# A change to a kernel

A Trainium2 kernel in Tile. Each change is traced through the code before it is run; then its result is given, and at the end why.

## The inputs

From the reference program:

~~~python
D_MODEL = 1024
BATCH = 1
SEQ = 256
DEPTH = 2
EPS = 1e-6
HEAD_DIM = 64
ATTN_Q_HEADS = 8
ATTN_KV_HEADS = 2
ATTN_GROUP = ATTN_Q_HEADS // ATTN_KV_HEADS
ATTN_WIDTH = ATTN_Q_HEADS * HEAD_DIM
KV_WIDTH = ATTN_KV_HEADS * HEAD_DIM
WINDOW = 128
ATTN_BLOCK = WINDOW
ROPE_THETA = 10000.0
SSM_HEADS = 8
SSM_HEAD_DIM = 64
SSM_WIDTH = SSM_HEADS * SSM_HEAD_DIM
SSM_GROUPS = 2
SSM_HEADS_PER_GROUP = SSM_HEADS // SSM_GROUPS
SSM_STATE = 128
CONV_WIDTH = 4
CONV_CH = SSM_WIDTH + 2 * SSM_GROUPS * SSM_STATE
CHUNK = 128
MIX_WIDTH = ATTN_WIDTH + SSM_WIDTH
IN_WIDTH = ATTN_WIDTH + 2 * KV_WIDTH + SSM_WIDTH + CONV_CH + SSM_HEADS
IN_SPLITS = [ATTN_WIDTH,
             ATTN_WIDTH + KV_WIDTH,
             ATTN_WIDTH + 2 * KV_WIDTH,
             ATTN_WIDTH + 2 * KV_WIDTH + SSM_WIDTH,
             ATTN_WIDTH + 2 * KV_WIDTH + SSM_WIDTH + CONV_CH]
FFN_DIM = 2816
N_EXPERTS = 8
TOP_K = 2
EXPERT_DIM = 3584
MOE_BLOCK = 256
N_DENSE = (DEPTH + 1) // 2
~~~

The reference program's inputs, by name, type and shape:

~~~text
x: float32 [1, 256, 1024]
c: float32 [1, 1024]
positions: int32 [1, 256]
ada_w: float32 [2, 1024, 6144]
ada_b: float32 [2, 6144]
norm_mix_g: float32 [2, 1024]
norm_ffn_g: float32 [2, 1024]
w_in: float32 [2, 1024, 2312]
w_out: float32 [2, 1024, 1024]
attn_sinks: float32 [2, 8]
conv_w: float32 [2, 4, 1024]
conv_b: float32 [2, 1024]
dt_bias: float32 [2, 8]
a_log: float32 [2, 8]
d_skip: float32 [2, 8]
ssm_norm_g: float32 [2, 512]
ffn_w_gate: float32 [1, 1024, 2816]
ffn_w_up: float32 [1, 1024, 2816]
ffn_w_down: float32 [1, 2816, 1024]
router_w: float32 [1, 1024, 8]
moe_w_gate: float32 [1, 8, 1024, 3584]
moe_w_up: float32 [1, 8, 1024, 3584]
moe_w_down: float32 [1, 8, 3584, 1024]
final_norm_g: float32 [1024]
~~~

## The kernel

This version passes the check below. Parts that the changes do not touch are left out, as marked.

~~~python
import numpy as np
from contextlib import ExitStack
import concourse.bass as bass
import concourse.tile as tile
from concourse import mybir
F32 = mybir.dt.float32
F32R = mybir.dt.float32r
I32 = mybir.dt.int32
U32 = mybir.dt.uint32
AF = mybir.ActivationFunctionType
OP = mybir.AluOpType
AX = mybir.AxisListType
P = 128
D = 1024
KT = D // P
T = 256
DEPTH = 2
EPS = 1e-6
IN_W = 2312
FFN = 2816
NE = 8
ED = 3584
CAP = P
NEG = -1.0e30
RAW = 2080
RAW_BUFS = 8
SPLIT_BUFS = 5
LOOK = 2
DT_Y = 2
# ... lines 30 to 38 stand in the diff
    left = 2.0 * np.pi
    parts = []
    for bits in (9, 11, 11):
        e = np.floor(np.log2(left))
        q = 2.0 ** (e - bits + 1)
        v = np.floor(left / q) * q
        parts.append(float(v))
        left -= v
    parts.append(float(np.float32(left)))
    return parts
class Weight:
    def __init__(self, parts, nk, width):
        self.parts, self.half, self.width = parts, nk // 2, width
    def _at(self, which, k):
        t = self.parts[k // self.half][which]
        o = (k % self.half) * self.width
        return t[:, o:o + self.width]
    def hi(self, k, a=0, b=None):
# ... lines 57 to 59 left out
class Stream:
    def __init__(self, nc, raw_pool, split_pool, units):
        self.nc, self.raw_pool, self.split_pool, self.units = nc, raw_pool, split_pool, units
        self.loaded = 0
        self.held = 0
        self.spare = []
        self.borrowed = {}
        self.tiles = {}
        self.parts = {}
        self.next = 0
        self.split_to = 0
        self.split_unit = None
        self.split_half = 0
        self.split_count = 0
        self.used_count = 0
    def pump(self):
        while self.loaded < len(self.units):
# ... lines 77 to 88 left out
    def load(self, j, parts):
        base = 0
        loads = self.units[j]["loads"]
        if callable(loads):
            loads = loads()
        for t in parts:
# ... lines 95 to 110 left out
        self.tiles[j] = parts
    def lend(self, limit, parts):
        self.spare.append((limit, parts))
        self.pump()
# ... lines 115 to 122 left out
    def _split(self):
        if self.split_unit is None:
            j = self.split_to
            while j < len(self.units) and self.units[j]["kind"] != "w":
                j += 1
            if j not in self.tiles:
                return False
            self.split_unit, self.split_half = j, 0
            self.parts[j] = []
        nc, j = self.nc, self.split_unit
        h = self.units[j]["n"] // 2
        a = h * self.split_half
        hi = self.split_pool.tile([P, RAW // 2], F32R, name="hi")
        lo = self.split_pool.tile([P, RAW // 2], F32R, name="lo")
        for o, t in self.view(j, a, a + h):
            w = t.shape[-1]
            self.last_hi = nc.scalar.activation(hi[:, o:o + w], t, AF.Copy).ins
            self.last_lo = nc.vector.tensor_tensor(lo[:, o:o + w], t, hi[:, o:o + w].bitcast(F32), op=OP.subtract).ins
        self.parts[j].append((hi, lo))
        self.split_half += 1
        self.split_count += 1
        if self.split_half == 2:
# ... lines 145 to 152 stand in the diff
        u = self.units[j]
        assert u["kind"] == "w" and u["tag"] == tag, (u["tag"], tag)
        self.next += 1
        while j not in self.parts or len(self.parts[j]) < 2:
            assert self._split()
        return Weight(self.parts.pop(j), nk, u["n"] // nk)
    def used(self):
        self.used_count += 1
        self.prime()
    def take_m(self, tag):
        j = self.next
        u = self.units[j]
        assert u["kind"] == "m" and u["tag"] == tag and j in self.tiles, (u["tag"], tag)
        self.next += 1
        return j
# ... lines 168 to 174 left out
    def take_raw(self, tag):
        j = self.next
        u = self.units[j]
        assert u["kind"] == "raw" and u["tag"] == tag, (u["tag"], tag)
        self.next += 1
        return j, self.tiles[j][0]
    def release(self, j):
        if j in self.borrowed:
            self.spare.append(self.borrowed.pop(j))
# ... lines 184 to 186 left out
def trunk(ctx, tc, x, c, positions, ada_w, ada_b, norm_mix_g, norm_ffn_g, w_in, w_out, attn_sinks,
          conv_w, conv_b, dt_bias, a_log, d_skip, ssm_norm_g, ffn_w_gate, ffn_w_up, ffn_w_down,
          router_w, moe_w_gate, moe_w_up, moe_w_down, final_norm_g, inv_freq, out, dbg=None):
    nc = tc.nc
    V, A, G, PE = nc.vector, nc.scalar, nc.gpsimd, nc.tensor
    const = ctx.enter_context(tc.tile_pool(name="const", bufs=1))
    raw_pool = ctx.enter_context(tc.tile_pool(name="raws", bufs=RAW_BUFS))
    split_pool = ctx.enter_context(tc.tile_pool(name="splits", bufs=SPLIT_BUFS))
    act = ctx.enter_context(tc.tile_pool(name="act", bufs=1))
    psum = ctx.enter_context(tc.tile_pool(name="psum", bufs=1, space=bass.MemoryType.PSUM))
    def ps(tag):
        return psum.tile([P, 512], F32, name="ps_" + tag, tag=tag, bufs={"w": 3, "m": 3, "d": 1, "a": 1}[tag])
    def bcast_rows(src, n, off=0):
        return bass.AP(tensor=src.tensor, offset=src.offset + off, ap=[[0, P], [1, n]])
    units = []
    def add_w(tag, loads, n):
        units.append(dict(kind="w", tag=tag, loads=loads, n=n))
    def add_cols(tag, w2d, c0, width):
        for kh in range(2):
            src = w2d[kh * 512:(kh + 1) * 512, c0:c0 + width].rearrange("(k p) f -> p k f", p=P)
            add_w(tag, [(0, 4 * width, src)], 4 * width)
    def add_rows(tag, w2d, r0, nrow):
        src = w2d[r0:r0 + nrow * P, :].rearrange("(k p) f -> p k f", p=P)
        add_w(tag, [(0, nrow * D, src)], nrow * D)
    def add_ada(l, g, k):
        units.append(dict(kind="raw", tag=("ada", l, g, k), n=2048,
# ... lines 213 to 216 left out
    def win_units(l):
        out_ = []
        for tag, c0, width in WIN:
            if width == 256:
                src = w_in[l, :, c0:c0 + width].rearrange("(k p) f -> p k f", p=P)
                out_.append(lambda s=src, t=tag: add_w((t, l), [(0, 8 * 256, s)], 8 * 256))
            else:
                for kh in range(2):
                    src = w_in[l, kh * 512:(kh + 1) * 512, c0:c0 + width].rearrange("(k p) f -> p k f", p=P)
                    out_.append(lambda s=src, t=tag, w=width: add_w((t, l), [(0, 4 * w, s)], 4 * w))
        return out_
    def ffn_units():
        out_ = []
        def add_d(r0):
            src = ffn_w_down[0, r0:r0 + 256, :].rearrange("(k p) f -> p k f", p=P)
            out_.append(lambda s=src: add_w(("d", "ffn"), [(0, 2048, s)], 2048))
        for c0 in range(0, FFN, 256):
            for wt, tag in ((ffn_w_gate[0], "g"), (ffn_w_up[0], "u")):
                src = wt[:, c0:c0 + 256].rearrange("(k p) f -> p k f", p=P)
                out_.append(lambda s=src, t=tag: add_w((t, "ffn"), [(0, 2048, s)], 2048))
            if c0:
                add_d(c0 - 256)
        add_d(FFN - 256)
        return out_
    def add_ada_half(l, part, k2):
        src = ada_w[l, k2 * 2 * P:(k2 + 1) * 2 * P, 4096 + part * D:4096 + (part + 1) * D].rearrange("(k p) f -> p k f", p=P)
        units.append(dict(kind="raw", tag=("adah", l, part, k2), n=2048, loads=[(0, 2048, src)]))
# ... lines 244 to 247 left out
    def add_first(half, k2):
        rows = ada_w[0, k2 * 2 * P:(k2 + 1) * 2 * P, :]
        units.append(dict(kind="raw", tag=("first", half, k2), n=2048, loads=[
            (i * D, (i + 1) * D, rows[:, i * D + half * 512:i * D + half * 512 + 512].rearrange("(k p) f -> p k f", p=P))
# ... lines 252 to 257 left out
    for i, j in enumerate(FIRST):
        win0[j]()
        for k2 in FIRST_FILL.get(i, ()):
            add_first(1, k2)
        for _ in range(FILL[i]):
# ... lines 263 to 273 left out
    for i, f in enumerate(ffn_units()):
        f()
        for _ in range(ada_at[i]):
# ... lines 277 to 284 left out
    kinds = "HLHLHLHL"
    expert_at = {0: 0}
    half = P // 2
    chunks = [(c0, min(1024, ED - c0)) for c0 in range(0, ED, 1024)]
    LAST = len(chunks) - 1
    def add_m(tag, w4d, p, r0, rows, c0, width):
        def loads():
            e = expert_at[p]
            if isinstance(e, int):
                src = w4d[0, e, r0:r0 + rows, c0:c0 + width].rearrange("(k p) f -> p k f", p=P)
            else:
                src = w4d[0, bass.ds(e, 1), r0:r0 + rows, c0:c0 + width].rearrange("e (k p) f -> p (e k) f", p=P)
            return [(0, 2048, src)]
        units.append(dict(kind="w" if kinds[p] == "H" else "m", tag=(tag, p), loads=loads, n=2048))
    def add_down(p, ch):
# ... lines 300 to 316 stand in the diff
    G.iota(jp, pattern=[[1, P]], base=0, channel_multiplier=-1, allow_small_or_imprecise_dtypes=True)
    iota_t = const.tile([P, T], F32)
    G.iota(iota_t, pattern=[[1, T]], base=1, channel_multiplier=0, allow_small_or_imprecise_dtypes=True)
    ident = const.tile([P, P], F32)
    V.tensor_scalar(ident, jp, 0.0, None, op0=OP.is_equal)
    rank_at = const.tile([P, NE], F32)
    G.iota(rank_at, pattern=[[1, NE // 2], [NE // 2, 2]], base=0, channel_multiplier=0, allow_small_or_imprecise_dtypes=True)
    pick8 = const.tile([P, NE], F32)
    V.tensor_reduce(pick8, ident.rearrange("p (i c) -> p c i", i=4)[:, 0:NE, :], axis=AX.X, op=OP.add)
    tri = const.tile([P, P], F32)
    V.tensor_scalar(tri, jp, 0.0, None, op0=OP.is_ge)
    BF = mybir.dt.bfloat16
    before = const.tile([P, P], BF)
    V.tensor_scalar(before, jp, 0.0, None, op0=OP.is_gt)
    masks = act.tile([P, 2, 2 * T], BF, name="masks", tag="masks")
# ... lines 332 to 352 left out
    crow = act.tile([P, D], F32, name="crow", tag="misc")[0:8, 0:P]
    nc.scalar.dma_start(crow, bass.AP(tensor=c.tensor, offset=c.offset, ap=[[P, 8], [1, P]]))
    xtok = act.tile([P, 2, D], F32, name="xtok", tag="A8")
# ... lines 356 to 368 left out
    V.scalar_tensor_tensor(ct, cth, 1.0, ct, op0=OP.add, op1=OP.mult)
    total = act.tile([P, 2], F32, name="total", tag="ftot")
    for b in range(2):
        junk = act.tile([P, D], F32, name="junk", tag="adar")
        started = A.activation(junk, xtok[:, b, :], AF.Square, accum_out=total[:, b:b + 1])
    with tc.issue_after(started.ins):
# ... lines 375 to 382 left out
        for i, t in enumerate((attn_sinks, dt_bias, a_log, d_skip)):
# ... lines 384 to 411 left out
        V.tensor_scalar(half, half, 0.5, None, op0=OP.mult)
# ... lines 413 to 415 left out
    def angles():
# ... lines 417 to 419 left out
        tmp = act.tile([P, 8, 2, 32], F32, name="tmp", tag="rm", bufs=2)
# ... lines 421 to 444 left out
    def first_step(half, k2):
# ... lines 446 to 449 left out
        for k in range(2):
            for i in range(2):
                q = k * 2 + i
                PE.matmul(p[32 * q:32 * q + 32, :], ct[:, k2 * 2 + k:k2 * 2 + k + 1].to_broadcast([P, 32]),
                          t[:, i * D + k * 512:i * D + (k + 1) * 512], start=(k2 == 0), stop=(k2 == 3))
        S.release(j)
        if k2 == 3:
            ada_ps[1] = act.tile([P, D], F32, name="adar", tag="adar")[:, 0:512]
# ... lines 458 to 469 left out
    def ada_late(l, g, k):
        j, t = S.take_raw(("ada", l, g, k))
        if k == 0:
            ada_acc[g] = act.tile([P, 2048], F32, name="adacc", tag=("A8", "B8", "xbc")[g])
# ... lines 474 to 482 left out
    def half_late(l, part, k2):
        j, t = S.take_raw(("adah", l, part, k2))
        if k2 == 0:
            ada_acc[3] = act.tile([P, D], F32, name="adacc", tag="cx")
        acc = ada_acc[3]
        for k in range(2):
            kk = k2 * 2 + k
            tk = t[:, k * D:(k + 1) * D]
# ... lines 491 to 496 left out
        if k2 == 3:
# ... lines 498 to 500 left out
            r = act.tile([P, D], F32, name="adar", tag="adar")
# ... lines 502 to 509 left out
    def ada_out(l, g, p):
        r = act.tile([P, D], F32, name="adar", tag="adar")[:, 0:512]
# ... lines 512 to 518 left out
    def ada_half(l, part, k2):
# ... lines 520 to 523 left out
        for k in range(2):
            kk = k2 * 2 + k
            for i in range(2):
                q = k * 2 + i
                PE.matmul(p[32 * q:32 * q + 32, :], ct[:, kk:kk + 1].to_broadcast([P, 32]),
                          t[:, k * D + i * 512:k * D + (i + 1) * 512], start=(k2 == 0), stop=(k2 == 3))
        S.release(j)
        if k2 == 3:
            r = act.tile([P, D], F32, name="adar", tag="adar")[:, 0:512]
# ... lines 533 to 543 left out
    def rsqrt(ss, scale, n, tag):
# ... lines 545 to 554 left out
        for _ in range(3):
# ... lines 556 to 560 left out
    class Norm:
        def __init__(self, total=None):
            self.p, self.total = None, total
        def add(self, k):
            if self.p is None:
# ... lines 566 to 570 left out
        def rstd(self):
            if self.total is not None:
                return rsqrt(self.total, 1.0 / D, 2, "n")
# ... lines 574 to 578 left out
            return rsqrt(p2[:, 0:2], 1.0 / D, 2, "n")
# ... lines 580 to 595 left out
        hi, lo = h
# ... lines 597 to 608 left out
    def spawn(gen):
        chains.append([gen, 0])
    def tick(n=1):
        for _ in range(n):
            for ch in list(chains):
# ... lines 614 to 616 left out
                try:
                    w_ = next(ch[0])
# ... lines 619 to 621 left out
    def drain():
        while chains:
# ... lines 624 to 629 left out
    def feat_half(l, h, tag, banks, kh, mid=None, late=None):
        hi, lo = h
        w = S.take((tag, l), 4)
        for hf in range(2):
            ks = (2 * hf, 2 * hf + 1)
            if len(banks) == 3:
                for k in ks:
                    kk_ = kh * 4 + k
                    mm3(banks[2][0:8, 0:T], w.hi(k, 512, 520), w.lo(k, 512, 520), hi[:, kk_, :], lo[:, kk_, :],
                        kk_ == 0, kk_ == KT - 1)
            for i in range(4):
                b = banks[i // 2][:, (i % 2) * T:(i % 2 + 1) * T]
# ... lines 642 to 654 left out
    def feat_tile(l, h, tag):
        banks = [ps("w"), ps("w")] + [ps("m")] * (tag == "bc")
        for kh in range(2):
            feat_half(l, h, tag, banks, kh)
        return banks
    def tok_tile(l, h, tag, width):
        hi, lo = h
        bs = [ps("w"), ps("w")]
        nk = 2048 // width
        for kh in range(KT // nk):
            w = S.take((tag, l), nk)
            for hf in range(2):
                for b in range(2):
                    for k in range(hf * nk // 2, (hf + 1) * nk // 2):
                        kk_ = kh * nk + k
                        mm3(bs[b][:, 0:width], hi[:, kk_, b * P:(b + 1) * P], lo[:, kk_, b * P:(b + 1) * P],
# ... lines 671 to 681 left out
    def mixer(l, h, second=None, third=None):
        xbc = act.tile([P, 8, T], F32, name="xbc", tag="xbc")
# ... lines 684 to 693 left out
        qT = xbc[:, 0:4, :]
# ... lines 695 to 707 left out
        def rope(src, nh, b, dst):
            n = nh * 64
            m1 = act.tile([P, 512], F32, name="rm1", tag="rm", bufs=2)
            m2 = act.tile([P, 512], F32, name="rm2", tag="rm", bufs=2)
# ... lines 712 to 739 left out
        def attn_scores(n, hf):
# ... lines 741 to 743 left out
            banks = [ps("m"), ps("m")]
            for bk in banks:
                PE.matmul(bk, identb, (amask2 if n else amask4).rearrange("p a b -> p (a b)"), start=True, stop=False,
                          skip_group_check=True)
            for j in range(nh):
                i = hf * 2 + j if n else j
                for g, bk in enumerate(banks):
# ... lines 751 to 754 left out
            for g, bk in enumerate(banks):
                spawn(attn_unit(n, g, hf, bk))
        def attn_unit(n, g, hf, bk):
# ... lines 758 to 781 left out
            nb = 2 if n else 1
            for kb in range(nb):
# ... lines 784 to 787 left out
            pt = act.tile([P, nb, nh, P], F32, name="pt", tag="pt", bufs=2)
# ... lines 789 to 791 left out
            for j in range(nh):
                o_ = av[64 * (j % 2):64 * (j % 2) + 64, (j // 2) * P:(j // 2 + 1) * P]
                for kb in range(nb):
                    PE.matmul(o_, vtok[:, kb, g * 64:(g + 1) * 64], pt[:, kb, j, :], start=(kb == 0), stop=(kb == nb - 1))
# ... lines 796 to 800 left out
        def q_chain(bsq):
# ... lines 802 to 815 left out
            for i, u in enumerate(units_s):
# ... lines 817 to 827 left out
        def conv(b0, b1, base):
            for i in range(4):
# ... lines 830 to 833 left out
                acc = xbc[:, ci, :]
                A.activation(acc, src, AF.Identity, scale=cw[3], bias=cb)
                for s_ in (1, 2, 3):
                    V.scalar_tensor_tensor(acc[:, s_:], src[:, :T - s_], cw[3 - s_], acc[:, s_:], op0=OP.mult, op1=OP.add)
            yield 1
            for i in range(base, base + 4, 2):
                th = act.tile([P, 512], F32, name="th", tag="rm", bufs=2)
                xv = xbc[:, i:i + 2, :].rearrange("p i t -> p (i t)")
# ... lines 842 to 846 left out
        def wait_for(*keys):
            while not all(k in ready for k in keys):
                yield 1
        def dt_chain(bx):
            v_, e_, u_, s_, q_, _ = (dv[:, i, :] for i in range(6))
# ... lines 852 to 859 left out
            V.scalar_tensor_tensor(u_, v_, -1.0, v_, op0=OP.mult, op1=OP.min)
            A.activation(e_, u_, AF.Exp)
            yield 1
            V.tensor_scalar(u_, e_, 2.0, None, op0=OP.add)
            V.reciprocal(u_, u_)
            V.tensor_tensor(s_, e_, u_, op=OP.mult)
            V.tensor_tensor(u_, s_, s_, op=OP.mult)
            V.tensor_scalar(q_, u_, 1.0 / 17, None, op0=OP.mult)
            for dd in (15, 13, 11, 9, 7, 5, 3):
                V.scalar_tensor_tensor(q_, q_, 1.0 / dd, u_, op0=OP.add, op1=OP.mult)
            V.scalar_tensor_tensor(q_, q_, 1.0, s_, op0=OP.add, op1=OP.mult)
# ... lines 871 to 887 left out
        def bc_chain(b0, b1):
# ... lines 889 to 891 left out
            for ch in range(2):
                for g in range(2):
                    i = ch * 2 + g
                    PE.matmul(cb_ps[:, i * P:(i + 1) * P], xbc[:, 4 + g, ch * P:(ch + 1) * P],
                              xbc[:, 6 + g, ch * P:(ch + 1) * P], start=True, stop=True)
# ... lines 897 to 900 left out
            for g in range(2):
                PE.transpose(bt_ps[:, g * P:(g + 1) * P], xbc[:, 4 + g, 0:P], ident)
# ... lines 903 to 926 left out
        def x_chain(b0, b1):
# ... lines 928 to 931 left out
            for b in range(2):
                p = ps("m")
                for i in range(4):
                    PE.transpose(p[:, i * P:(i + 1) * P], xbc[:, i, b * P:(b + 1) * P], ident)
# ... lines 936 to 949 left out
            for ch in range(2):
# ... lines 951 to 956 left out
                if ch == 1:
                    yoff = ps("m")
                    for g in range(2):
                        PE.matmul(yoff[:, g * 256:(g + 1) * 256], xbc[:, 6 + g, P:T], hp[:, g * 256:(g + 1) * 256],
# ... lines 961 to 963 left out
                if ch == 1:
                    t_ = act.tile([P, 512], F32, name="yo", tag="rm", bufs=2)
# ... lines 966 to 996 left out
        if l == 0:
            S.prime()
# ... lines 999 to 1010 left out
        else:
            S.prime()
# ... lines 1013 to 1030 left out
        mixed.extend((mhi, mlo))
        ready.add("win")
        return mhi, mlo, ready
    def out_proj(l, m, norm, route=None):
        mhi, mlo, ready = m
        banks = [ps("w"), ps("w"), ps("w"), ps("d")]
        for n, kp in enumerate(WO_ORDER):
            while (("mix", kp) if kp < 2 else ("ssm", kp - 2)) not in ready:
                tick()
            if l == 1 and n == 0:
                assert {"y", "k", "qt"} <= ready
                S.lend(first_moe + LIMIT, lambda: [act.tile([P, D], F32, name="slot", tag=t) for t in ("cx", "qr")])
            w = S.take(("wo", l), 2)
            if n == 3 and route:
                route.prepare()
                S.lend(first_moe + LATE_LIMIT, lambda: [act.tile([P, D], F32, name="slot", tag=t) for t in ("misc", "adar")])
                S.lend(first_moe + LIMIT, lambda: [act.tile([P, 2 * D], F32, name="slot", tag="xbc")])
                S.lend(first_moe + SM_LIMIT, lambda: [act.tile([P, 512], F32, name="slot", tag="sm", bufs=4) for _ in range(4)])
            for k in range(2):
                kk_ = 2 * kp + k
                last = n == 3 and k == 1
                for m_ in range(8):
                    b = banks[m_ // 2][:, (m_ % 2) * T:(m_ % 2 + 1) * T]
# ... lines 1054 to 1065 left out
    def ffn(h, fill):
        hi, lo = h
# ... lines 1068 to 1071 left out
        def filler():
            count[0] += 1
            for _ in range(ada_at[count[0] - 1]):
                fill.pop(0)()
        def proj(tag, i):
            b = ps("m")
            w = S.take((tag, "ffn"), 8)
            for hf in range(2):
                for m_ in range(2):
                    for k in range(4 * hf, 4 * hf + 4):
                        mm3(b[:, m_ * T:(m_ + 1) * T], w.hi(k, m_ * P, (m_ + 1) * P), w.lo(k, m_ * P, (m_ + 1) * P),
                            hi[:, k, :], lo[:, k, :], k == 0 and m_ == 0, k == KT - 1)
                S.used()
            filler()
            return b
# ... lines 1087 to 1095 left out
        prev = None
        for i in range(nh):
            g = proj("g", i)
            u = proj("u", i)
            sg = act.tile([P, 512], F32, name="sg", tag="rm", bufs=2)
            A.activation(sg, g, AF.Silu)
            V.tensor_tensor(sg, sg, u, op=OP.mult)
            hh = act.tile([P, 2, T], F32R, name="hh", tag="mt", bufs=2)
            hl = act.tile([P, 2, T], F32R, name="hl", tag="pt", bufs=2)
            sgv = sg.rearrange("p (a b) -> p a b", a=2)
            A.activation(hh, sgv, AF.Copy)
            V.tensor_tensor(hl, sgv, hh.bitcast(F32), op=OP.subtract)
            if prev:
                down(*prev)
            prev = (i, hh, hl)
        down(*prev)
        assert not fill
        return dn
    def overflow(cnt_i, slot, gfull, htok_h, htok_l):
# ... lines 1115 to 1117 left out
        with tc.If(cnt > 0):
            with tc.For_i(0, NE, 1) as e:
                overflow_expert(e, ecol, slot, gfull, htok_h, htok_l)
    def overflow_expert(e, ecol, slot, gfull, htok_h, htok_l):
        sel = act.tile([P, NE], F32, name="osel", tag="osel")
        V.tensor_scalar(sel, iota8, ecol, None, op0=OP.is_equal)
# ... lines 1124 to 1126 left out
        oh = act.tile([P, 2, P], F32, name="ooh", tag="kr")
        for b in range(2):
            V.scalar_tensor_tensor(junk, slot[:, b, :], 1.0, sel, op0=OP.mult, op1=OP.mult, accum_out=so[:, b:b + 1])
            V.tensor_copy(mvo[:, b, 0:1], tok1[:, b:b + 1])
            V.scalar_tensor_tensor(junk, gfull[:, b, :], 1.0, sel, op0=OP.mult, op1=OP.mult, accum_out=mvo[:, b, 1:2])
            V.tensor_scalar(oh[:, b, :], iota_t[:, 0:P], so[:, b:b + 1], None, op0=OP.is_equal)
        V.tensor_scalar(ecol, ecol, 1.0, None, op0=OP.add)
        p_ = ps("m")
        for b in range(2):
            PE.matmul(p_[:, 0:2], oh[:, b, :], mvo[:, b, :], start=(b == 0), stop=(b == 1))
        info = act.tile([P, 2], F32, name="oinfo", tag="oinfo")
        V.tensor_copy(info, p_[:, 0:2])
        xg = act.tile([P, KT, P], F32, name="oxg", tag="xbc")
        for k in range(KT):
            p_ = ps("m")
            n = 0
            for src in (htok_h, htok_l):
                for b in range(2):
                    PE.matmul(p_[:, 0:P], src[:, b, k * P:(k + 1) * P].bitcast(F32), oh[:, b, :], start=(n == 0), stop=(n == 3))
                    n += 1
            V.tensor_copy(xg[:, k, :], p_[:, 0:P])
        def load(w, r0, c0):
            t = act.tile([P, 512], F32, name="ow", tag="sm", bufs=4)
            nc.scalar.dma_start(t, w[0, bass.ds(e, 1), r0:r0 + P, c0:c0 + 512].rearrange("e p f -> p (e f)"))
            return t
        y = (ps("w"), ps("m"))
        for ch in range(7):
            gu = []
            for w in (moe_w_gate, moe_w_up):
# ... lines 1156 to 1158 left out
                gu.append(b)
            sg = act.tile([P, 512], F32, name="osg", tag="mt", bufs=2)
            A.activation(sg, gu[0], AF.Silu)
            V.tensor_tensor(sg, sg, gu[1], op=OP.mult)
            p_ = ps("m")
            for j in range(4):
                PE.transpose(p_[:, j * P:(j + 1) * P], sg[:, j * P:(j + 1) * P], ident)
# ... lines 1166 to 1181 left out
    class Route:
        def __init__(self, amp, norm):
            self.amp, self.norm = amp, norm
        def prepare(self):
            amp, sh = self.amp, mod(1, 3)
            self.diag = [act.tile([P, 4, P], F32, name="diag", tag="mt", bufs=2) for _ in range(2)]
            self.shb = [act.tile([P, 512], F32, name="shb", tag="pt", bufs=2) for _ in range(2)]
# ... lines 1189 to 1213 left out
        def add(self, k):
# ... lines 1215 to 1217 left out
            if k % 4 == 3:
                hf = k // 4
                for b in range(2):
# ... lines 1221 to 1224 left out
                    self.xp.append((hf, b, p_))
    def moe(route):
# ... lines 1227 to 1241 left out
        slot = act.tile([P, 2, NE], F32, name="slot", tag="slot")
# ... lines 1243 to 1255 left out
        V.scalar_tensor_tensor(slot, pp[:, 0:16].rearrange("p (b e) -> p b e", b=2), 1.0, msk, op0=OP.add, op1=OP.mult)
        htok_h = act.tile([P, 2, D], F32R, name="htok_h", tag="A8")
        htok_l = act.tile([P, 2, D], F32R, name="htok_l", tag="B8")
        def token_rows(hf):
            for hf_, b, p_ in route.xp:
# ... lines 1261 to 1263 left out
                t = act.tile([P, 512], F32, name="ht", tag="rm", bufs=2)
# ... lines 1265 to 1267 left out
        def onehot(ps_):
            oh = act.tile([P, 2, 2, P], F32R, name="oh", tag="hp")
            for q, p in enumerate(ps_):
                for b in range(2):
                    col = slot[:, b, 0:1] if p == 0 else pick[:, 0, b, p:p + 1]
                    if kinds[p] == "H":
                        i_ = V.tensor_scalar(oh[:, b, q, :], iota_t[:, 0:P], col, None, op0=OP.is_equal)
                    else:
                        i_ = V.tensor_scalar(oh[:, b, q, :].rearrange("p (c s) -> p c s", c=2),
                                             iota_t[:, None, 0:half].to_broadcast([P, 2, half]), col, None, op0=OP.is_equal)
                    oh_ins[0] = i_.ins
            return oh
# ... lines 1280 to 1282 left out
        oh0 = onehot((0,))
# ... lines 1284 to 1297 left out
        wide = act.tile([P, 4, NE, NE], F32, name="sort", tag="sq", bufs=3)
        at, gt, both = wide[:, 0], wide[:, 1], wide[:, 2:4]
# ... lines 1300 to 1304 left out
        V.tensor_reduce(rank, gt, axis=AX.X, op=OP.add)
        V.tensor_tensor(at, rank[:, None, :].to_broadcast([P, NE, NE]), rank_at[:, :, None].to_broadcast([P, NE, NE]), op=OP.is_equal)
        V.tensor_tensor(gt, at, iota8[:, None, :].to_broadcast([P, NE, NE]), op=OP.mult)
        V.tensor_reduce(who, gt, axis=AX.X, op=OP.add)
# ... lines 1309 to 1313 left out
        for i, src in enumerate((slot, gfull)):
# ... lines 1315 to 1318 left out
        V.tensor_scalar(cap, cap, float(half), None, op0=OP.add)
        V.scalar_tensor_tensor(over, cp[:, 0:8], 0.0, cap, op0=OP.add, op1=OP.subtract)
        late_slot = act.tile([P, 2, NE], F32, name="late_slot", tag="eac")
        V.tensor_tensor(late_slot, slot, cap[:, None, :].to_broadcast([P, 2, NE]), op=OP.subtract)
        V.tensor_scalar(late_slot, late_slot, 0.0, None, op0=OP.max)
        cmax = act.tile([P, 1], F32, name="cmax", tag="cmax")
        V.tensor_reduce(cmax, over, axis=AX.X, op=OP.max)
        V.tensor_scalar(cmax, cmax, 0.0, None, op0=OP.max)
        cnt_i = act.tile([P, 1], I32, name="cnt_i", tag="cnt_i")
        V.tensor_copy(cnt_i, cmax)
        inf = act.tile([P, NE, 2], F32, name="inf", tag="inf")
        after_onehot.close()
        def info(ps_, oh):
            n = len(ps_)
            p_ = ps("m")
            for q, p in enumerate(ps_):
                for b in range(2):
                    PE.matmul(p_[:, q * 2:q * 2 + 2], oh[:, b, q, :].bitcast(F32), mv[:, b, p, :], start=(b == 0), stop=(b == 1))
            V.tensor_copy(inf[:, ps_[0]:ps_[0] + n, :], p_[:, 0:2 * n].rearrange("p (q c) -> p q c", q=n))
        xh = act.tile([P, 2, KT, P], F32R, name="xh", tag="act_hi")
        xl = act.tile([P, KT, half], F32, name="xl", tag="masks")
        def gather_part(ps_, oh, k2):
            n = len(ps_)
            banks = []
            for src in (htok_h, htok_l):
                p_ = ps("m")
                banks.append(p_[:, 0:2 * n * P].rearrange("p (k q s) -> p k q s", k=2, q=n))
                for k in range(2):
                    f = k2 * 2 + k
                    for b in range(2):
                        PE.matmul(p_[:, k * n * P:(k + 1) * n * P], src[:, b, f * P:(f + 1) * P],
                                  oh[:, b, 0:n].rearrange("p q s -> p (q s)"), start=(b == 0), stop=(b == 1))
            ks = slice(k2 * 2, k2 * 2 + 2)
            for q, p in enumerate(ps_):
                if kinds[p] == "L":
                    A.activation(xl[:, ks], banks[0][:, :, q, 0:half], AF.Copy)
                    V.tensor_tensor(xl[:, ks], banks[1][:, :, q, 0:half], xl[:, ks], op=OP.add)
                else:
                    A.activation(xh[:, 0, ks], banks[0][:, :, q], AF.Copy)
# ... lines 1358 to 1364 stand in the diff
            if pend:
                pend.pop(0)()
        def projl(tag, p, width, b):
            nk, wide = 2048 // width, width // 2
            for u in range(KT // nk):
                j = S.take_m((tag, p))
                for k in range(nk):
                    kk_ = u * nk + k
                    for c_ in range(2):
                        o_ = k * width + c_ * wide
                        PE.matmul(b[half * c_:half * (c_ + 1), 0:wide], xl[:, kk_, :],
                                  S.col(j, o_, o_ + wide), start=(kk_ == 0), stop=(kk_ == KT - 1), skip_group_check=True)
                S.release(j)
            step_pend()
        def transpl(sg, width):
            nm = width // 2 // P
            p_ = ps("m")
            for m_ in range(nm):
                PE.transpose(p_[:, m_ * P:(m_ + 1) * P], sg[:, m_ * P:(m_ + 1) * P], ident)
# ... lines 1384 to 1386 left out
        def downl(p, ch, y, ht):
            c0, width = chunks[ch]
            nm = width // 2 // P
            for u in range(width // 256):
                j = S.take_m(("d", p))
                for t_ in range(2):
                    ft = u * 2 + t_
                    for c_ in range(2):
                        PE.matmul(y[half * c_:half * (c_ + 1), :], ht[:, ft % nm, ft // nm, :],
                                  S.col(j, t_ * D + c_ * 512, t_ * D + (c_ + 1) * 512), start=(ch == 0 and ft == 0),
                                  stop=(c0 + (ft + 1) * P == ED), skip_group_check=True)
                S.release(j)
        def proj(tag, p, banks, parts=()):
            parts = list(parts)
            nb = len(banks)
            nk = 4 // nb
            for kh in range(KT // nk):
                w = S.take((tag, p), nk)
                for k in range(nk):
                    kk_ = kh * nk + k
                    if parts and kk_ % 2 == 0:
                        parts.pop(0)()
                    for n, b in enumerate(banks):
                        cols = (n * 512, (n + 1) * 512)
                        mm3(b, xh[:, 0, kk_, :], xh[:, 1, kk_, :], w.hi(k, *cols), w.lo(k, *cols), kk_ == 0, kk_ == KT - 1)
                    if nb == 2 or k % 2:
                        S.used()
            while parts:
                parts.pop(0)()
            step_pend()
        def transp(sgs):
            out_ = []
            for sg in sgs:
                p_ = ps("m")
                for j in range(4):
                    PE.transpose(p_[:, j * P:(j + 1) * P], sg[:, j * P:(j + 1) * P], ident)
# ... lines 1423 to 1429 left out
                out_.append((hh, hl))
            return out_
        def down(p, ch, y, hs):
            for u in range(chunks[ch][1] // 256):
                w = S.take(("d", p), 2)
                for k in range(2):
                    ft = u * 2 + k
                    hh, hl = hs[ft // 4]
                    for n_ in range(2):
                        mm3(y[n_], hh[:, ft % 4, :], hl[:, ft % 4, :], w.hi(k, n_ * 512, (n_ + 1) * 512),
                            w.lo(k, n_ * 512, (n_ + 1) * 512), ch == 0 and ft == 0, chunks[ch][0] + (ft + 1) * P == ED)
                    S.used()
        def combine(e, y):
            gcol = inf[:, e, 1:2]
            yh, yl = [], []
            for y_ in (y if kinds[e] == "H" else y[:1]):
                yh.append(act.tile([P, 512], F32R, name="yh", tag="sm", bufs=4))
                yl.append(act.tile([P, 512], F32R, name="yl", tag="sm", bufs=4))
                A.activation(yh[-1], y_, AF.Copy, scale=gcol)
                V.scalar_tensor_tensor(yl[-1], y_, gcol, yh[-1].bitcast(F32), op0=OP.mult, op1=OP.subtract)
            oht = act.tile([P, T], F32R, name="oht", tag="kr")
            V.tensor_scalar(oht, iota_t, inf[:, e, 0:1], None, op0=OP.is_equal)
            def piece(m2):
                p_ = ps("m")
                for k in range(2):
                    m_ = m2 * 2 + k
                    c0 = m_ % 4 * P
                    i, rows = (m_ // 4, slice(0, P)) if kinds[e] == "H" else (0, slice(m_ // 4 * half, (m_ // 4 + 1) * half))
                    PE.matmul(p_[:, k * T:(k + 1) * T], yh[i][rows, c0:c0 + P], oht[rows], start=True, stop=False)
                    PE.matmul(p_[:, k * T:(k + 1) * T], yl[i][rows, c0:c0 + P], oht[rows], start=False, stop=True)
                for k in range(2):
                    m_ = m2 * 2 + k
                    V.scalar_tensor_tensor(xT[:, m_, :], p_[:, k * T:(k + 1) * T], mod(1, 5)[:, m_:m_ + 1], xT[:, m_, :],
# ... lines 1463 to 1527 stand in the diff
        nc.scalar.dma_start(fgb, bcast_rows(final_norm_g, D))
        for hf in range(2):
            p_ = ps("m")
            for k in range(4):
                kk_ = hf * 4 + k
                PE.matmul(p_[:, k * P:(k + 1) * P], mod(1, 5)[:, kk_:kk_ + 1].to_broadcast([P, P]), ident, start=True, stop=True)
            A.activation(gate[half * hf:half * (hf + 1), :], p_[half * hf:half * (hf + 1), :], AF.Copy)
# ... lines 1535 to 1552 stand in the diff
        ss = act.tile([P, 2, 2], F32, name="fss", tag="gs")
        sq = act.tile([P, D], F32, name="fsq", tag="adar")[:, 0:512]
        t = act.tile([P, 512], F32, name="yt", tag="sm", bufs=4)
        yh = act.tile([P, 2, 512], F32R, name="yhs", tag="qr")[:, 0]
        yl = act.tile([P, 512], F32R, name="yl", tag="rm", bufs=2)
        V.scalar_tensor_tensor(t, y, gcol, gate, op0=OP.mult, op1=OP.mult)
        A.activation(yh, t, AF.Copy)
        V.tensor_tensor(yl, t, yh.bitcast(F32), op=OP.subtract)
        for hf in range(2):
            sl = slice(hf * 512, (hf + 1) * 512)
            rows = slice(half * hf, half * (hf + 1))
            for b in range(2):
                p_ = banks[hf, b]
                for i, w in enumerate((yh, yl)):
                    PE.matmul(p_, oht[rows, b * P:(b + 1) * P], w[rows], start=False, stop=(i == 1), skip_group_check=True)
                A.activation(sq, p_, AF.Square, accum_out=ss[:, b, hf:hf + 1])
                V.tensor_tensor(ot[:, b, sl], p_, fgb[:, sl], op=OP.mult)
        tot = act.tile([P, 2], F32, name="ftot", tag="ftot")
        V.tensor_tensor(tot, ss[:, :, 0], ss[:, :, 1], op=OP.add)
        r = rsqrt(tot, 1.0 / D, 2, "n")
        for b in range(2):
            for hf in range(2):
                sl = slice(hf * 512, (hf + 1) * 512)
                if hf:
                    A.activation(ot[:, b, sl], ot[:, b, sl], AF.Copy, scale=r[:, b:b + 1])
                else:
                    V.tensor_scalar(ot[:, b, sl], ot[:, b, sl], r[:, b:b + 1], None, op0=OP.mult)
                nc.sync.dma_start(out[0, b * P:(b + 1) * P, sl], ot[:, b, sl])
# ... lines 1581 to 1589 left out
    def second():
        first_out(1)
        late_vectors()
        amps.append(make_amp(0, 0, slice(4, KT)))
# ... lines 1594 to 1596 left out
    for n in FILL:
        filler.append(steps[:n])
# ... lines 1599 to 1621 left out
_INS = ["x", "c", "positions", "ada_w", "ada_b", "norm_mix_g", "norm_ffn_g", "w_in", "w_out", "attn_sinks", "conv_w",
        "conv_b", "dt_bias", "a_log", "d_skip", "ssm_norm_g", "ffn_w_gate", "ffn_w_up", "ffn_w_down", "router_w",
        "moe_w_gate", "moe_w_up", "moe_w_down", "final_norm_g"]
def inv_freq_table():
    return (10000.0 ** (-np.arange(0, 64, 2) / 64.0)).astype(np.float32)
def kernel(**inputs):
# ... lines 1628 to 1631 left out
    for name in _INS:
        a = np.ascontiguousarray(inputs[name])
        arrays["in_" + name] = a
        args.append(nc.dram_tensor("in_" + name, a.shape, mybir.dt.from_np(a.dtype), kind="ExternalInput").ap())
    f = inv_freq_table()
    arrays["in_inv_freq"] = f
    args.append(nc.dram_tensor("in_inv_freq", f.shape, mybir.dt.from_np(f.dtype), kind="ExternalInput").ap())
    args.append(nc.dram_tensor("out_0", (1, T, D), F32, kind="ExternalOutput").ap())
# ... lines 1640 to 1643 left out
~~~

## The check

Each version is built for the chip and then run in the instruction-level simulator with its race detector on. The run must end, and the outputs must be finite and agree with the reference within bounds. A version can fail by a data race, a semaphore race, a deadlock, NaN or inf, wrong values, a read of memory that it has not written, or a refusal by the build. The simulator fills memory that was never written with NaN and refuses most reads of bytes that still belong to an earlier tile. Tile gives a tile its slot at its first write; tiles of one tag take their slots in the order in which the code first writes them, while other ready work may be reordered; a deadlock over slots is found when the kernel is built.

## Change 1, to the kernel above

~~~diff
--- before.py
+++ after.py
@@ -30,9 +30,10 @@
 DEC_Y = 1
 ATT_Y = 4
 LATE_I = 1
-SM_LIMIT = 38
+SM_LIMIT = 72
 LIMIT = 166
 LATE_LIMIT = 330
+ROWS_LIMIT = 326
 LATE_FFN = 33
 TWO_PI = [6.28125, 0.0019340515136718750, 1.25590001e-06, 1.15e-12]
 def two_pi_parts():
@@ -145,8 +146,13 @@
             self.split_unit, self.split_to = None, j + 1
             self.release(j)
         return True
+    def near(self):
+        j = self.split_to if self.split_unit is None else self.split_unit
+        while j < len(self.units) and self.units[j]["kind"] != "w":
+            j += 1
+        return not any(u["kind"] == "m" for u in self.units[self.next + 2:j])
     def prime(self, n=LOOK):
-        while self.split_count < self.used_count + n and self._split():
+        while self.split_count < self.used_count + n and self.near() and self._split():
             pass
     def take(self, tag, nk):
         j = self.next
@@ -300,17 +306,20 @@
         c0, width = chunks[ch]
         for r0 in range(c0, c0 + width, 2 * P):
             add_m("d", moe_w_down, p, r0, 2 * P, 0, D)
+    even = [(q, ch) for ch in range(LAST + 1) for q in range(2)]
+    ahead_by_one = [(0, 0), (0, 1), (1, 0), (0, 2), (1, 1), (0, 3), (1, 2), (1, 3)]
+    items = [(p + q, ch) for p, order in ((0, ahead_by_one), (2, even), (4, even), (6, ahead_by_one)) for q, ch in order]
     first_moe = len(units)
     pend_d = None
-    for p in range(NE):
-        for ch, (c0, width) in enumerate(chunks):
-            rows = 2048 // width * P
-            for wt, tag in ((moe_w_gate, "g"), (moe_w_up, "u")):
-                for r0 in range(0, D, rows):
-                    add_m(tag, wt, p, r0, rows, c0, width)
-            if pend_d is not None:
-                add_down(*pend_d)
-            pend_d = (p, ch)
+    for p, ch in items:
+        c0, width = chunks[ch]
+        rows = 2048 // width * P
+        for wt, tag in ((moe_w_gate, "g"), (moe_w_up, "u")):
+            for r0 in range(0, D, rows):
+                add_m(tag, wt, p, r0, rows, c0, width)
+        if pend_d is not None:
+            add_down(*pend_d)
+        pend_d = (p, ch)
     add_down(*pend_d)
     S = Stream(nc, raw_pool, split_pool, units)
     jp = const.tile([P, P], F32)
@@ -1358,7 +1367,7 @@
                     V.tensor_copy(xh[:, 1, ks], banks[1][:, :, q])
         def gather(ps_, oh):
             return [lambda k2=k2: gather_part(ps_, oh, k2) for k2 in range(4)] + [lambda: info(ps_, oh)]
-        together = [(0,), (1, 2), (3, 4), (5, 6), (7,)]
+        together = {(0, 1): (1,), (1, LAST): (2, 3), (3, LAST): (4, 5), (5, LAST): (6, 7)}
         S.lend(len(units), lambda: [act.tile([P, 2 * D], F32, name="slot", tag="act_lo")])
         pend = []
         def step_pend():
@@ -1463,65 +1472,70 @@
                                            op0=OP.mult, op1=OP.add)
             return [lambda m2=m2: piece(m2) for m2 in range(4)]
         def flip(t):
-            sg_, p, ch, _ = t
+            sg_, p, ch = t
             if kinds[p] == "H":
                 hs = transp(sg_)
                 return lambda y: down(p, ch, y, hs)
             ht = transpl(sg_[0], chunks[ch][1])
             return lambda y: downl(p, ch, y[0], ht)
         prev = None
-        for p in range(NE):
+        y = {}
+        for p, ch in items:
             kind = kinds[p]
-            if p == 4:
+            width = chunks[ch][1]
+            final = (p, ch) == items[-1]
+            if (p, ch) == (4, 0):
+                while pend:
+                    step_pend()
                 overflow(cnt_i, late_slot, gfull, htok_h, htok_l)
                 S.lend(first_moe + LATE_LIMIT, lambda: [act.tile([P, D], F32, name="slot", tag=t) for t in ("cx", "qr")])
-                S.lend(first_moe + LATE_LIMIT, lambda: [act.tile([P, 2 * D], F32, name="slot", tag="xbc")])
-            parts = gather((0,), oh0) if p == 0 else ()
-            for ch, (c0, width) in enumerate(chunks):
-                final = (p, ch) == (NE - 1, LAST)
-                if final:
-                    fin = prefinish(p, inf)
-                nb = width // 512 if kind == "H" else 1
-                g = [ps("w") for _ in range(nb)]
-                if kind == "H":
-                    proj("g", p, g, parts)
-                else:
-                    projl("g", p, width, g[0])
-                parts = ()
-                if prev is not None:
-                    step = flip(prev)
-                u = [ps(t) for t in ("w", "m")[:nb]]
-                if kind == "H":
-                    proj("u", p, u)
-                else:
-                    projl("u", p, width, u[0])
-                ahead = together[p // 2 + 1] if ch == LAST and p % 2 == 0 else None
-                if ahead:
-                    oh = onehot(ahead)
-                wide = 512 if kind == "H" else width // 2
-                sg = []
-                for g_, u_ in zip(g, u):
-                    s_ = act.tile([P, 512], F32, name="sg", tag="rm", bufs=2)
-                    A.activation(s_[:, 0:wide], g_[:, 0:wide], AF.Silu)
-                    V.tensor_tensor(s_[:, 0:wide], s_[:, 0:wide], u_[:, 0:wide], op=OP.mult)
-                    sg.append(s_)
-                if ch == LAST and kind == "L" and p + 1 < NE:
-                    S.prime()
-                now = (sg, p, ch, None)
-                if final:
-                    tail = flip(now)
-                if prev is not None:
-                    step(prev[3])
-                    if prev[2] == LAST:
-                        pend.extend(combine(prev[1], prev[3]))
-                if ch == 0:
-                    y = (ps("d"), ps("a")) if kind == "H" else (ps("d"),)
-                if ahead:
-                    for f in gather(ahead, oh):
-                        f()
-                prev = (sg, p, ch, y)
+                S.lend(first_moe + ROWS_LIMIT, lambda: [act.tile([P, 2 * D], F32, name="slot", tag="xbc")])
+            if final:
+                while pend:
+                    step_pend()
+                fin = prefinish(p, inf)
+            nb = width // 512 if kind == "H" else 1
+            g = [ps("w") for _ in range(nb)]
+            if kind == "H":
+                proj("g", p, g, gather((0,), oh0) if (p, ch) == (0, 0) else ())
+            else:
+                projl("g", p, width, g[0])
+            if prev is not None:
+                step = flip(prev)
+            u = [ps(t) for t in ("w", "m")[:nb]]
+            if kind == "H":
+                proj("u", p, u)
+            else:
+                projl("u", p, width, u[0])
+                S.prime(LOOK + 2)
+            ahead = together.get((p, ch))
+            if ahead:
+                oh = onehot(ahead)
+            wide = 512 if kind == "H" else width // 2
+            sg = []
+            for g_, u_ in zip(g, u):
+                s_ = act.tile([P, 512], F32, name="sg", tag="rm", bufs=2)
+                A.activation(s_[:, 0:wide], g_[:, 0:wide], AF.Silu)
+                V.tensor_tensor(s_[:, 0:wide], s_[:, 0:wide], u_[:, 0:wide], op=OP.mult)
+                sg.append(s_)
+            if final:
+                for b in range(2):
+                    xbank(1, b, fin[3])
+                tail = flip((sg, p, ch))
+            if ahead:
+                for f in gather(ahead, oh):
+                    f()
+            if prev is not None:
+                step(y[prev[1]])
+                if prev[2] == LAST:
+                    while pend:
+                        step_pend()
+                    pend.extend(combine(prev[1], y[prev[1]]))
+            if ch == 0:
+                y[p] = (ps("d"), ps("a")) if kind == "H" else (ps("m"),)
+            prev = (sg, p, ch)
         assert not pend
-        finish(prev[1], prev[3][0], fin, inf, lambda: tail(prev[3]))
+        finish(p, y[p][0], fin, inf, lambda: tail(y[p]))
     def prefinish(e, inf):
         rows = act.tile([P, 2, D], F32, name="rows", tag="xbc")
         gate, fgb = rows[:, 0, 0:512], rows[:, 1]
@@ -1535,18 +1549,16 @@
         oht = act.tile([P, T], F32R, name="oht", tag="kr")
         V.tensor_scalar(oht, iota_t, inf[:, e, 0:1], None, op0=OP.is_equal)
         banks = {}
-        for hf, b in ((0, 0), (0, 1), (1, 0)):
-            banks[hf, b] = ps("w" if hf else "m")
-            xbank(hf, b, banks[hf, b])
+        for b in range(2):
+            xbank(0, b, banks)
         return gate, fgb, oht, banks
-    def xbank(hf, b, p_):
+    def xbank(hf, b, banks):
+        p_ = banks[hf, b] = ps(("da"[b], "w")[hf])
         for k in range(4):
             PE.matmul(p_[:, k * P:(k + 1) * P], xT[:, hf * 4 + k, b * P:(b + 1) * P], ident,
                       start=(k == 0), stop=False, skip_group_check=True)
     def finish(e, y, fin, inf, last_down):
         gate, fgb, oht, banks = fin
-        banks[1, 1] = ps("w")
-        xbank(1, 1, banks[1, 1])
         last_down()
         gcol = inf[:, e, 1:2]
         ot = act.tile([P, 2, D], F32, name="ot", tag="A8")
~~~

### Trace

1. Hunks in order.
- Constants: `SM_LIMIT` 38 to 72; new `ROWS_LIMIT = 326` for the second `xbc` loan.
- `near()` gates `prime`; `take` still calls `_split` directly.
- MoE units follow `items`, which interleaves an H expert with an L expert.
- `together` is keyed by (p, ch); touches `oh` (tag `hp`), `xh`, `xl`, `inf`.
- Main loop: `pend` drains, `S.prime(LOOK + 2)` after L, gather before `step`, L accumulator moves from tag `d` to tag `m` (3 bufs).
- `prefinish`/`xbank`: half 0 goes to banks `d`, `a`; half 1 to `w`, after the last Silu.

2. Order. `chunks` widths are 1024, 1024, 1024, 512, LAST = 3. Items: (0,0),(0,1),(1,0),(0,2),(1,1),(0,3),(1,2),(1,3); then (2,0),(3,0)...(2,3),(3,3); same for 4, 5; then (6,0),(6,1),(7,0),(6,2),(7,1),(6,3),(7,2),(7,3). Units per item are g, u, then the previous item's down, and the loop takes `proj g`, `proj u`, `step(y[prev[1]])` in that order, so the tag asserts hold. Each expert starts at ch 0, so `y[prev[1]]` exists before `step`.

3. Gathers. Is `xl` or `xh` overwritten while in use? (0,1) gathers expert 1 into `xl`, first read at (1,0). (1,3) gathers (2,3) after its own u projection; the last `xh` read of expert 0 was at (0,3). (3,3) and (5,3) repeat this. `oh` holds q = 0, 1, and 2·2·128 = 512 columns fit a bank. `inf[:, 2:4]` is written by `info` before `combine(2)`. `xh`, `xl` and `inf` are one tile each, tracked by Tile.

4. Does the held `y` of an L expert starve tag `m`? One slot is held from the first `downl` until `combine`. The remaining users, two slots:
- H item with nb = 2: `transpl` p_ is copied out and freed; u[1] is held during proj u, while `step_pend` runs one `piece`, whose p_ takes the third slot and is freed by the VectorE update of `xT`. Total 3.
- L item: `transp` takes two p_ one after the other, each freed by its copies; u is `w` only.
- (1,3): `gather_part` takes two `m` banks at once beside y[1]: total 3, freed by the copies before the next part. `info` takes one.
- (0,0): gather parts use two while u[1] is unwritten.
No point asks for a fourth live slot. `ps("m")` for y[p] is called at ch 0 but first written in the next item, after that item's u[1] was read by the multiply.

5. `overflow` at (4,0). prev is (3,3), whose down has not run, so y[3] stays live in `m` across the `If`. Inside, `y = (ps("w"), ps("m"))` takes a second slot and the transpose `p_ = ps("m")` a third: exactly 3. The `gu` banks (lines 1156 to 1158) and lines 1166 to 1181 are left out. Before the change y[3] was held in `d` here, so `d` is now freer. `pend` holds `combine(2)` from item (3,3); the new drain runs all four pieces, so its four `sm` tiles and `kr` tile are released before `ow` (`sm`) and `ooh` (`kr`) are written.

6. Tag `sm` against the loan. Units per item: wide items 4+4, narrow ones 2+2, downs 4 or 2. Offsets from `first_moe`: (0,0) 0–7, (0,1) 8–19, (1,0) 20–31, (0,2) 32–43, (1,1) 44–55, (0,3) 56–63, (1,2) g, u 64–71, down(0,3) 72–73. `combine(0)` follows unit 73 and needs all four `sm` slots. A limit of 72 lends only to units up to the u loads of (1,2), released in `projl` before that point; even inclusively, unit 72 is consumed first. The comparison itself is in left-out lines. The old value gave the same relation: 3·8+2·4 = 32, +4+4 = 40, expert 1 start at 40; 38 also lay before `combine(0)`.

7. Other limits. Each expert has 28+14 = 42 units. Item (4,0) starts at 4·42 − 2 = 166 = `LIMIT`, as before. Total 336; the final item has g, u (4), down(7,2) (4), down(7,3) (2), so it starts at 326 = `ROWS_LIMIT`, where `prefinish` writes `rows` (`xbc`). Its down units start at 330 = `LATE_LIMIT`; `misc`, `adar`, `cx`, `qr` loans end with the u units, and `finish` writes `adar` and `qr` after those. In the old order the final item started at 326 too with limit 330 for `xbc`; the new bound is tighter.

8. `combine` sequencing. At (1,2) `combine(0)` gives four pieces; (1,3) runs two; (2,0) runs two, then `combine(1)` takes two `sm`. At (3,3) `combine(2)`, drained at (4,0). At (5,3) `combine(4)`; (6,0) runs two and `while pend: step_pend()` the rest before `combine(5)` allocates `sm` and `kr`. At (7,2) `combine(6)`, drained at the final item. `pend` is empty at the assert, since prev at the final item is (7,2).

9. Banks `d`, `a`. y[2] is first written in (3,0), long after `combine(0)` read y[0]. y[4] is written in (5,0), y[6] in (6,1). `xbank(0, b)` takes `"da"[b]` after `combine(6)` read y[6], and reads `xT` after the drained pieces, so it sees experts 0 to 6. In the final item g and u hold two `w` slots; bank (1,0) takes the third, bank (1,1) waits for g, freed by the Silu already issued. Three slots suffice. `m` holds y[7] and the `tail` transpose.

10. Accumulation flags. y of an L expert has its own bank; each half starts with `start=(ch == 0 and ft == 0)` on its own quadrants. The Trainium skill, PSUM page, states that a first matmul clears bits only in its bank and written quadrants, so interleaved groups in other banks leave it intact. `stop` occurs at c0 + 4·128 = 3584.

11. `transpl` and `transp` output tags are left out (1384–1386, 1423–1429). In the final item `tail`'s `ht` is written while `step`'s `ht` is live, as in the old code with prev (7,2).

12. Split pool. `S.prime(LOOK + 2)` holds up to 4 halves ahead of use against `SPLIT_BUFS = 5`, per tag `hi` and `lo`. A fifth is split only after earlier halves were used. `near()` stops a split whose unit lies beyond more than two `m` units; `take` at a `w` unit has j equal to the unit in hand, loaded since earlier ones are released. The copies sit on ScalarE ahead of the Silu and depend on DMAs whose slots earlier consumers free; `pump` is left out.

13. Weighing. No printed line yields a race, stale read or over-subscription. The riskiest new item is y[3] held in tag `m` across `overflow`, where the printed lines total exactly 3 slots; a deadlock at build is the residual risk, from left-out lines. The drain `while pend: step_pend()` before `overflow` closes the `sm`, `kr` and piece demand. The version is forecast to pass.

Verdict before the run: it passes the check (chance of passing: 70 in 100).

### Result

The version deadlocked.

~~~text
DeadlockException: Deadlock detected!
Tile hi_9447 (needed by I-9449, InstActivation from kernel.py::140) is waiting for a slot of tag 'hi' (without tag= or offset=, a tile's tag is its name) of pool 'splits' (bufs=5); all of that tag's slots are held by hi_8630, hi_8640, hi_9415, hi_9425, hi_9437.
Tile ps_m_8728 (needed by I-8700, BassTileConditionalBlock from kernel.py::1127) is waiting for a slot of tag 'm' of pool 'psum' (bufs=3); only 1 of that tag's slots is held (by ps_m_7576), but this control-flow block can't start until as many are free as its body uses.
If the tiles on a line above must be live at the same time, raise bufs= for their tag or give some of them another tag.
  line 1652, in kernel: with tile.TileContext(nc) as tc, ExitStack() as ctx:
~~~

## Trying a fix

Steps 4 and 5 missed this. The second line concerns `m`: `ps_m_7576`, by its number most likely `y[3]`, is the one slot held of 3. The block at 1127, `with tc.If(cnt > 0)`, starts only with as many slots free as its body uses, so two are too few. `y[3]` is released by `combine(3)`, after the g and u projections of (4,0) and down(3,3), all behind the block. The line that set it off is `(ps("m"),)`; formerly `d` held it. The `hi` line follows: its 5 holders wait for projections behind the block. The block needs a point with no live `m` tile. At (4,1), `combine(3)` has read `y[3]`, and `y[5]` is first written later, in that item's `step`. The start of (5,0) would keep two `rm` tiles; `d` cannot take `y[3]` beside `y[2]`. No other printed place has such a block.

~~~diff
--- before.py
+++ after.py
@@ -1485,5 +1485,5 @@
             width = chunks[ch][1]
             final = (p, ch) == items[-1]
-            if (p, ch) == (4, 0):
+            if (p, ch) == (4, 1):
                 while pend:
                     step_pend()
~~~

At (4,1) no `m` tile is live: `y[3]` has been read, `y[5]` is unwritten, and the drain finishes the two pieces left of `combine(3)`. One `rm` tile, the `sg` of (5,0), stays live, as one did in the old order. Newly, `y[4]` holds `a` as well as `d`; a left-out line of the body using `a` would deadlock, though its printed banks are `w` and `m`. The loans start later, which costs no slot. Passing is likely. Chance of passing: 77 in 100.

The patched version passed the check.

The run, in the simulator and not on a chip, confirms that the block can be placed at (4,1). `y[4]` holds the only slots of `d` and `a` there, so the build also shows that the body, left-out lines included, takes neither of these tags. The patch cures the fault and keeps the change's order of items. "The loans start later, which costs no slot" is false: from unit 166 until (4,1) the stream cannot borrow `cx`, `qr` or `xbc`. No other printed line needs mending.

## Why change 1 failed

The deciding rule comes from the message: a control-flow block starts only when as many slots of a tag are free as its body uses. The printed body calls `ps("m")` ten times before its `ch` loop (1 + 8 + 1) and again in each pass of that loop, for the bank of the four transposes; those calls can rotate through all three slots. In the earlier kernel y[3] sat in `d`, so it took no `m` slot at the block.

On a chip. The build stops while the instructions are being ordered, so no program exists and nothing reaches a chip.

The trace in hindsight. Step 5 reached the place and closed it wrongly: "Inside, `y = (ps("w"), ps("m"))` takes a second slot and the transpose `p_ = ps("m")` a third: exactly 3." It assumed that slots inside the `If` are granted tile by tile, as in straight-line code, and did not ask how many must be free at entry. Step 13 repeated the count of exactly 3. It named a deadlock here as the residual risk but laid it to left-out lines, although the printed calls can already rotate through all three slots, and it forecast a pass. The patched version enters the block with no live `m` tile.

To carry over. When a change moves a long-lived tile to another tag, check whether it is live across a `tc.If` or `tc.For_i` block whose body allocates that tag. Count the body's demand as slots that must all be free at entry, allow for every slot that its calls can rotate through, and do not rely on its peak of live tiles.
